# A change to a kernel

A Trainium2 kernel in raw Bass. Each change is traced through the code before it is run; then its result is given, and at the end why.

## The inputs

From the reference program:

~~~python
D_MODEL = 1024
BATCH = 1
SEQ = 512
DEPTH = 1
HEAD_DIM = 64
ROPE_THETA = 10000.0
RMS_EPS = 1e-6
NEG_INF = -1e30
BLOCK = 128
A_Q_HEADS = 8
A_KV_HEADS = 2
A_GROUP = A_Q_HEADS // A_KV_HEADS
WINDOW = 128
A_Q_WIDTH = A_Q_HEADS * HEAD_DIM
A_KV_WIDTH = A_KV_HEADS * HEAD_DIM
HY_WIDTH = D_MODEL // 2
HY_ORDER = 2
HY_DIRS = 2
HY_SHORT = 3
HY_BANDS = 16
HY_POS_DIM = 1 + 2 * HY_BANDS
HY_FILTER_HIDDEN = 64
HY_DECAY_TARGET = 1e-2
HY_FAST_PCT = 0.3
HY_SLOW_PCT = 1.5
C_HEADS = 4
C_WIDTH = C_HEADS * 2 * HEAD_DIM
N_BRANCH = 3
IN_SIZES = (A_Q_WIDTH, A_KV_WIDTH, A_KV_WIDTH, (HY_ORDER + 1) * HY_WIDTH, C_WIDTH, C_WIDTH, C_WIDTH, N_BRANCH * D_MODEL)
IN_COLS = sum(IN_SIZES)
IN_SPLITS = tuple(sum(IN_SIZES[:i + 1]) for i in range(len(IN_SIZES) - 1))
D_FF = -(-8 * D_MODEL // (3 * 256)) * 256
N_HEADS = D_MODEL // HEAD_DIM
N_FOX_HEADS = N_HEADS // 2
N_SB_HEADS = N_HEADS - N_FOX_HEADS
FOX_WIDTH = N_FOX_HEADS * HEAD_DIM
SB_WIDTH = N_SB_HEADS * HEAD_DIM
def setup_inputs(seed=0):
    out = dict(first_inputs(seed))
    for name, value in second_inputs(seed + 1).items():
        if name != "x":
            out[name + "_2"] = value
    return out
def setup_inputs(seed=0):
    import zlib
    import numpy as np
    out = dict(_drawn_inputs(seed))
    spreads = {}
    factors = {'sink_a': 8.0,
     'qn_a': 8.0,
     'kn_a': 8.0,
     'lam_q2': 2.769,
     'conv_b_2': 5.77,
     'subln_c': 3.019,
     'conv_b': 2.951,
     'filt_f1': 2.914,
     'filt_f2': 3.016,
     'fox_out_g_2': 3.291,
     'sb_out_g_2': 3.264,
     'ffn_norm_g_2': 2.796}
    for name, (base, spread) in spreads.items():
        noise = np.random.default_rng([zlib.crc32(name.encode()), seed]).standard_normal(out[name].shape)
        drawn = base * np.exp(spread * noise) if base else spread * noise
        out[name] = jnp.asarray(drawn.astype(out[name].dtype))
    for name, factor in factors.items():
        out[name] = (out[name] * factor).astype(out[name].dtype)
    return out
~~~

## The kernel

This version passes the check below. Parts that the changes do not touch are left out, as marked.

~~~python
import math
import numpy as np
import concourse.bass as bass
from concourse import mybir
F32 = mybir.dt.float32
F32R = mybir.dt.float32r
I32 = mybir.dt.int32
ALU = mybir.AluOpType
ACT = mybir.ActivationFunctionType
AX = mybir.AxisListType
S = 512
D = 1024
# ... lines 13 to 47 left out
def slot_table():
    table, offs, o = {}, [], 0
    for name, nk, n, mode in groups():
        first = len(offs)
        for _ in range(nk // 2):
# ... lines 53 to 77 left out
    def wait_ge(self, s, n):
        if n > self.had.get(id(s), 0):
            self.e.wait_ge(s, n)
            self.had[id(s)] = n
class Flow:
# ... lines 83 to 106 left out
    def pump(self, n=1):
        for _ in range(n):
# ... lines 109 to 117 left out
    done, bank, n, turn = {}, {}, 0, 0
# ... lines 119 to 122 left out
        bank[name] = 4 * turn if two else 7 if name == "fl" else 0
# ... lines 124 to 128 left out
def build(nc, d, out):
    B0 = 16512
    VEC, NV = vec_layout()
    TABLE, OFFS, _ = slot_table()
    RUN, PLACE, ORDER = run_order(TABLE)
# ... lines 134 to 146 left out
    SM = (NV * 4 + 31) // 32 * 32
    small = sb("small", 68 + SM / 1024, [128, 64])
    ones = sb("ones", 68 + (SM + 256) / 1024, [128, 128])
    assert SM + 256 + 512 <= 7 * 1024, NV
    ps = [nc.alloc_psum_tensor(f"ps{i}", [128, 512], F32) for i in range(8)]
    def col(name, i=0, n=1, p=128):
        o, _ = VEC[name]
# ... lines 154 to 249 left out
    in_vec, in_rest, in_z, in_w3, in_dec, in_tab, in_inv = (
        sem(n) for n in ("in_vec", "in_rest", "in_z", "in_w3", "in_dec", "in_tab", "in_inv"))
# ... lines 252 to 275 left out
    xT_tr, xT_tc, e_x, e_hi, e_lo, p_acc, q_mm, r_row, u_g, u_sr = (
        sem(n) for n in ("xT_tr", "xT_tc", "e_x", "e_hi", "e_lo", "p_acc", "q_mm", "r_row", "u_g", "u_sr"))
# ... lines 278 to 282 left out
    s_qk, s_z, s_ab, s_ln, s_sc, s_sum, s_tr, s_ev, s_pv = (
        sem(n) for n in ("s_qk", "s_z", "s_ab", "s_ln", "s_sc", "s_sum", "s_tr", "s_ev", "s_pv"))
    x_qk, x_mx, x_ex, x_tr, x_ea, x_ev, x_pv, x_nv = (
        sem(n) for n in ("x_qk", "x_mx", "x_ex", "x_tr", "x_ea", "x_ev", "x_pv", "x_nv"))
    o_c, o_sq, o_sc, o_tr, o_hi, o_lo = (sem(n) for n in ("o_c", "o_sq", "o_sc", "o_tr", "o_hi", "o_lo"))
    w_y, w_r, w_0, w_1 = (sem(n) for n in ("w_y", "w_r", "w_0", "w_1"))
    slot_end, own = {}, [0] * HL
    for nm, nk, cols, mode in RUN:
        first, n_s, _, _ = PLACE[nm]
# ... lines 292 to 322 left out
    def tensor_program(t):
        w, flow = Seen(t), Flow()
        free = [[] for _ in range(8)]
        nothing = lambda *_: None
        def take(b):
            for s, n in free[b]:
                w.wait_ge(s, n)
        def mm(o, l, r, first, last):
            return t.matmul(o, l, r, start=first, stop=last)
        def across(b, c, src):
            return t.transpose(ps[b][:, c * 128:(c + 1) * 128], src, ident)
        def group(name, act, ready, freed, rate=1, more=False, beside=None, last=True,
                  behind=None):
            first, n_s, n, mode = PLACE[name]
            for s, b, end in slots(flow, name, rate, nothing):
                i, bank = first + s, BANK[name] + b
                h = i % HL
                if b == 0:
                    w.wait_ge(lo_done[h], i // HL + 1)
                if s == 0 and not more:
                    take(bank)
                if s == 0 and beside:
                    beside(b, bank)
                for kk in range(2):
                    k = 2 * s + kk
                    ready(k, b)
                    ahi, alo = act(k)
                    if mode == "tok":
                        c0, c1 = kk * n, kk * n + n
                        rows = slice(b * 128, b * 128 + 128)
                        o = ps[bank][:, 0:n]
                        mm(o, ahi[:, rows], whi[h][:, c0:c1], s == 0 and kk == 0 and not (more or beside), False)
                        mm(o, ahi[:, rows], wlo[h][:, c0:c1], False, False)
                        op = mm(o, alo[:, rows], whi[h][:, c0:c1], False, last and end and kk == 1)
                    else:
                        c0 = kk * n + b * 128
                        o = ps[bank][:]
                        mm(o, whi[h][:, c0:c0 + 128], ahi, s == 0 and kk == 0 and not (more or beside), False)
                        mm(o, whi[h][:, c0:c0 + 128], alo, False, False)
                        op = mm(o, wlo[h][:, c0:c0 + 128], ahi, False, last and end and kk == 1)
                if end:
                    op.then_inc(blocks, 1)
                    reader = freed(b)
                    free[bank] = [reader] if reader else []
                elif b == (4 if mode == "tok" else n // 128) - 1:
                    op.then_inc(slot_read[h], 1)
                if behind:
                    behind(s, b)
        def hT(k):
            return hThi[:, k, :], hTlo[:, k, :]
        def h_ready(n):
            return (lambda k, b: w.wait_ge(e_lo, 8 * n - 8 + k + 1)) if n else (lambda k, b: w.wait_ge(n_lo, k + 1))
# ... lines 375 to 390 stand in the diff
                for i in range(4):
                    op = turned(4 + b, i)
                op.then_inc(n_tr, 1)
                free[4 + b] = [(n_lo, 4 + b + 1)]
        def x_turned():
            w.wait_ge(in_res, 16)
            for k in range(8):
                bank = 4 + k % 4
                take(bank)
                for i in range(4):
                    op = across(bank, i, x[:, i, k * 128:(k + 1) * 128])
                op.then_inc(xT_tr, 1)
                free[bank] = [(xT_tc, k + 1)]
                yield
        def token_squares(n, bank):
            w.wait_ge(p_acc, 17 * n - 1)
            take(bank)
            for i in range(4):
                op = mm(ps[bank][:, i:i + 1], sqs[:, i * 128:(i + 1) * 128], ones[:, 0:1], True, True)
            op.then_inc(q_mm, 1)
            free[bank] = [(r_row, 2 * n - 1)]
        def spread_roots(n, bank):
            w.wait_ge(p_acc, 17 * n + 1)
            take(bank)
            mm(ps[bank][:], ones[:], sqt[:], True, True).then_inc(q_mm, 1)
            free[bank] = [(r_row, 2 * n)]
        def filters():
            w.wait_ge(in_rest, 16)
            yield
            yield
            w.wait_ge(f_h, 1)
            take(7)
            for i in range(2):
                op = mm(ps[7][64 * i:64 * i + 64, :], col("w2", 0, 64, p=64), h1[:], True, True)
            op.then_inc(f_mlp, 1)
            free[7] = [(f_sin, 7)]
            yield
            yield
            w.wait_ge(f_h, 2)
            for o in range(2):
                w.wait_ge(f_ws, o + 2)
                for tt in range(4):
                    b = 4 + 2 * (tt % 2)
                    take(b)
                    take(b + 1)
                    for j in range(2):
                        rows = slice(64 * j, 64 * j + 64)
                        mm(ps[b + j][:], h2[rows, tt * 128:(tt + 1) * 128], w3[rows, 2 * o, :], True, True).then_inc(f_gen, 1)
# ... lines 439 to 441 left out
                for kt in range(2):
                    for odd in range(2):
                        for j, (tab, src) in enumerate(((cu, fs), (su, fd))):
# ... lines 445 to 447 left out
                            for t in range(2 * odd, 2 * odd + 2):
                                op = mm(ps[b][:], tab[:, t, kt * 128:(kt + 1) * 128], src[:, t, :], t % 2 == 0, t % 2 == 1)
# ... lines 450 to 454 left out
                for c in range(4):
                    op = mm(ps[6][:, c:c + 1], acc[:, c * 128:(c + 1) * 128], col("half"), True, True)
                op.then_inc(f_nrm, 1)
                free[6] = [(f_nv, 3 * o + 1)]
        def hyena():
            for o in range(2):
# ... lines 461 to 470 left out
                for f in range(4):
                    q = 4 * o + f
                    bp, bm = (4, 5) if f % 2 == 0 else (6, 7)
                    for bk, tab, s0 in ((bp, fwd[0], 0 if f < 2 else 2), (bm, fwd[1], 2 if f < 2 else 0)):
                        take(bk)
                        w.wait_ge(in_tab, 64)
                        for tt in range(2):
                            w.wait_ge(y_tk, 4 * o + s0 + tt + 1)
                            op = mm(ps[bk][:], tab[:, tt, f * 128:(f + 1) * 128], tok[:, s0 + tt, :], tt == 0, tt == 1)
# ... lines 480 to 483 left out
                for c in range(4):
                    q, b = 4 * o + c, 4 + c
                    take(b)
                    for o_, parts in ((ps[b][:, 0:256], ((U, 0, 0), (U, 0, 1), (W, 1, 2), (W, 1, 3))),
                                      (ps[b][:, 256:512], ((W, 1, 0), (W, 1, 1), (U, 0, 2), (U, 0, 3)))):
                        for i, (y, tb, f) in enumerate(parts):
                            w.wait_ge(y_fp, 2 * (4 * o + f) + 2)
                            op = mm(o_, y[:, f, c * 128:(c + 1) * 128], inv[tb][:, f, :], i == 0, i == 3)
# ... lines 492 to 508 left out
        def window():
            w.wait_ge(r_e, 8)
            def scores(u):
                n, h = w_units[u]
                k0, wd, _ = span_a(n)
                take(4)
                take(5)
                for i in range(2):
                    base = 64 * i
                    mm(ps[4 + i][:, 0:wd], qaT[base:base + 64, h, n * 128:(n + 1) * 128],
# ... lines 519 to 528 left out
            def values(u):
                n, h = w_units[u]
                k0, wd, _ = span_a(n)
# ... lines 532 to 534 left out
                for k in range(wd // 128):
                    for i in range(2):
                        op = mm(ps[7][64 * i:64 * i + 64, h * 128:(h + 1) * 128], va[:, k0 + k, 64 * i:64 * i + 64],
# ... lines 538 to 550 left out
        def differential():
            w.wait_ge(r_e, 16)
            w.wait_ge(vc_c, 4)
            def scores(u):
                n, h = c_units[u]
                for c in range(2):
                    take(4 + c)
                    mm(ps[4 + c][:], qcT[64 * c:64 * c + 64, h, n * 128:(n + 1) * 128], kcT[64 * c:64 * c + 64, h, :],
# ... lines 559 to 567 left out
            def values(u):
# ... lines 569 to 572 left out
                for k in range(4):
                    op = mm(ps[7][:, h * 128:(h + 1) * 128], PTc[u % 3][:, k * 128:(k + 1) * 128],
# ... lines 575 to 609 left out
        def out_norm_piece(q, k):
            w.wait_ge(o_sc, 3 * q + 3)
            across(6, 3, W5[5][:, k * 128:(k + 1) * 128]).then_inc(o_tr, 1)
            return o_lo, 4 * q + k + 1
        def stick():
            w.wait_ge(qk_c, 8)
            def scores(u):
                n, wd = s_units[u][0], 128 * (s_units[u][0] + 1)
                for i in range(2):
                    take(4 + i)
                    base, j = 64 * i, s_units[u][1] // 2
                    mm(ps[4 + i][:, 0:wd], sqT[base:base + 64, j, n * 128:(n + 1) * 128], skT[base:base + 64, j, 0:wd], True, False)
                w.wait_ge(s_mk, 2)
                for i in range(2):
                    mm(ps[4 + i][:, n * 128:wd], identR[:], mkR[:], False, True).then_inc(s_qk, 1)
                    free[4 + i] = [(s_z, u + i + 1)]
            def turn(u):
# ... lines 627 to 630 left out
                if u >= 12 and u % 8 > 3:
                    read.append(out_norm_piece(u // 8 - 1, u % 8 - 4))
# ... lines 633 to 636 left out
            def values(u):
# ... lines 638 to 642 left out
                for k in range(n + 1):
                    op = mm(ps[7][:, h * 64:(h + 1) * 64], PT2[u % 2][:, k * 128:(k + 1) * 128], sv[:, k, h * 64:(h + 1) * 64],
# ... lines 645 to 657 left out
        def fox():
            def scores(u):
                n, h = pairs[u]
                wd = 128 * (n + 1)
                w.wait_ge(qk_c, 16)
                for i in range(2):
                    b = score_bank(u + i)
                    take(b)
                    mm(ps[b][:, 0:wd], Qf[64 * i:64 * i + 64, h // 2, n * 128:(n + 1) * 128], Kf[64 * i:64 * i + 64, h // 2, 0:wd],
                       True, False)
                w.wait_ge(s_mk, 3)
                for i in range(2):
                    b = score_bank(u + i)
                    mm(ps[b][:, n * 128:wd], identR[:], mkR[:], False, True).then_inc(x_qk, 1)
                    free[b] = [(x_mx, u + i + 1)]
            def turn(u):
                wd, b = 128 * (pairs[u][0] + 1), 4 + u % 2
                w.wait_ge(x_ex, u + 1)
                take(b)
                for k in range(wd // 128):
                    op = across(b, k, Tf[u % 6][:, k * 128:(k + 1) * 128])
                op.then_inc(x_tr, 1)
                free[b] = [(x_ea if u % 2 else x_ev, u // 2 + 1)]
            def values(u):
                n, h = pairs[u]
                b = 6 if n > 1 else 7
                w.wait_ge(x_ea if u % 2 else x_ev, u // 2 + 1)
                w.wait_ge(fv_c, 4)
                if h == 0:
                    take(b)
                for k in range(n + 1):
                    op = mm(ps[b][:, h * 64:(h + 1) * 64], PTf[u % 4][:, k * 128:(k + 1) * 128], fv[:, k, h * 64:(h + 1) * 64],
                            k == 0, k == n)
                op.then_inc(x_pv, 1)
                if h == 7:
                    free[b] = [(x_nv, 2 * (13, 15, 29, 31).index(u) + 2)]
            for u in range(38):
                while u == 3 and not fox_go:
                    yield
                if u < 32 and u % 2 == 0:
                    scores(u)
                if 3 <= u < 35:
                    turn(u - 3)
                if u in (7, 22, 26):
                    out_norm_turn({7: 3, 22: 4, 26: 5}[u], 3)
                if 5 <= u < 37:
                    values(u - 5)
# ... lines 705 to 711 stand in the diff
            group("hy%d" % g, hT, h_ready(0), lambda b: (cv_v, 2 * (4 * g + b) + 2), 2, behind=None if g else norm_rest)
        for half in range(2):
            group("gB%d" % half, hT, h_ready(0), lambda b: (g_t, 4 * half + b + 1), 2)
        flow.drain()
        def four_steps():
            for _ in range(4):
                yield
        flow.beside.append(four_steps())
        rotary_group("qa", 0, 4, 2)
        flow.drain()
        rotary_group("kva", 1, 1)
        rotary_group("qc", 2, 4)
        rotary_group("kc", 3, 4)
        for half in range(2):
            group("bB%d" % half, lambda k: (obhi[:, k, :], oblo[:, k, :]), lambda k, b: w.wait_ge(ob_lo, 4),
                  lambda b: (b_v, 4 * half + b + 1), 2)
        flow.beside.append(window())
        group("vc", hT, h_ready(0), lambda b: (vc_c, b + 1), 3)
        flow.flush()
        for half in range(2):
            group("gA%d" % half, hT, h_ready(0), lambda b: (g_t, 8 + 4 * half + b + 1), 4 - half)
        flow.drain()
        flow.beside.append(differential())
        for half in range(2):
            group("bA%d" % half, lambda k: (oahi[:, k, :], oalo[:, k, :]), lambda k, b: w.wait_ge(oa_lo, 4),
                  lambda b: (b_v, 8 + 4 * half + b + 1), 2)
        for half in range(2):
            group("gC%d" % half, hT, h_ready(0), lambda b: (g_t, 16 + 4 * half + b + 1), 2)
        flow.drain()
        flow.beside.append(x_turned())
        for half in range(2):
            group("bC%d" % half, lambda k: (ochi[:, k, :], oclo[:, k, :]), lambda k, b: w.wait_ge(oc_lo, 4),
                  lambda b: (b_v, 16 + 4 * half + b + 1), 2)
        flow.drain()
        residual("wo%d", 1, lambda k: (mhi[:, k, :], mlo[:, k, :]), lambda k, b: w.wait_ge(m_lo, k + 1))
        flow.later(2, lambda: token_squares(1, 0))
        flow.later(3, lambda: spread_roots(1, 1))
        for j in range(11):
            group("up%d" % j, hT, h_ready(1), lambda b: (u_g, 2 * j + b + 1) if b < 2 else (u_m, 2 * j + b - 1))
        flow.flush()
        residual("dn%d", 2, lambda k: (achi[:, k, :], aclo[:, k, :]), lambda k, b: w.wait_ge(u_lo, k + 1))
        flow.later(2, lambda: token_squares(2, 4))
        flow.later(3, lambda: spread_roots(2, 5))
        group("sq", hT, h_ready(2), lambda b: (qk_c, b + 1))
        group("sk", hT, h_ready(2), lambda b: (qk_c, 4 + b + 1))
        group("fl", hT, h_ready(2), lambda b: (fl_v, 1))
# ... lines 758 to 781 left out
    def vector_program(v):
# ... lines 783 to 941 left out
        def rope_tables():
            cosv, sinv = (col(n, 0, 256).rearrange("p (t d) -> p t d", t=4) for n in ("cos", "sin"))
            for gi, nm in enumerate(("qna", "kna", "qnc", "knc")):
                o, _ = VEC[nm]
# ... lines 946 to 989 left out
        def window():
# ... lines 991 to 993 left out
            def lowest(u):
                n, h = w_units[u]
                _, wd, m0 = span_a(n)
# ... lines 997 to 1031 left out
                if half and b % 2:
                    w.wait_ge(b_v, 16 + k + 1)
                    w.wait_ge(b_p, k + 1)
                    v.tensor_tensor(m, m, gt, ALU.add).then_inc(b_d, 1)
                def low():
                    w.wait_ge(m_hi, k + 1)
                    v.scalar_tensor_tensor(mlo[:, k, :], m, 0.5, mhi[:, k, :].bitcast(F32), ALU.mult, ALU.subtract).then_inc(m_lo, 1)
                flow.later(1, low)
            return evac
        def differential():
            w.wait_ge(l_v, 4)
            def highest(u):
                o = 24 + 16 * (u % 4)
                for c in range(2):
                    oo = o + 8 * c
                    w.wait_ge(c_qk, 2 * u + c + 1)
                    v.tensor_reduce(st[:, oo:oo + 1], ps[4 + c][:], AX.X, ALU.max).then_inc(c_mx, 1)
                    w.wait_ge(c_mx, 4 * u + 2 * c + 1)
                    v.tensor_scalar(st[:, oo + 1:oo + 2], st[:, oo:oo + 1], -0.125, None, ALU.mult).then_inc(c_mx, 1)
            def combine(u):
                n, h = c_units[u]
                o, P0, P1 = 24 + 16 * (u % 4), Pc[2 * (u % 3)], Pc[2 * (u % 3) + 1]
                c = 16 + 4 * (n % 2) + h
                w.wait_ge(c_ex, 2 * u + 2)
                v.reciprocal(st[:, o + 3:o + 4], st[:, o + 10:o + 11]).then_inc(c_cb, 1)
                w.wait_ge(c_cb, 4 * u + 1)
                v.scalar_tensor_tensor(st[:, o + 4:o + 5], st[:, o + 3:o + 4], lam, st[:, o + 2:o + 3], ALU.mult,
                                       ALU.mult).then_inc(c_cb, 1)
                v.reciprocal(st[:, c:c + 1], st[:, o + 2:o + 3]).then_inc(c_cb, 1)
                w.wait_ge(c_cb, 4 * u + 3)
                v.scalar_tensor_tensor(P0[:], P1[:], st[:, o + 4:o + 5], P0[:], ALU.mult, ALU.add).then_inc(c_cb, 1)
            def scaled_out(n):
                c = 16 + 4 * (n % 2)
                w.wait_ge(c_pv, 4 * n + 4)
                w.wait_ge(c_cb, 16 * n + 16)
                if n:
                    w.wait_ge(c_ot, n)
                v.tensor_tensor(heads(ocs[:], 4), heads(ps[7][:], 4), st[:, c:c + 4].unsqueeze(2).to_broadcast([128, 4, 128]),
                                ALU.mult).then_inc(c_oc, 1)
            def squares(n):
                w.wait_ge(c_sq, n + 1)
                if n:
                    w.wait_ge(c_rn, 4 * n)
                v.tensor_reduce(st[:, 100:104], heads(oc[:], 4), AX.X, ALU.add).then_inc(c_ss, 1)
            def low(n):
                w.wait_ge(oc_hi, n + 1)
                v.scalar_tensor_tensor(oclo[:, :, n * 128:(n + 1) * 128], ps[6][:].rearrange("p (j t) -> p j t", j=4),
# ... lines 1079 to 1088 stand in the diff
                    squares((u - 7) // 4)
                if 3 <= u < 19 and (u - 3) % 4 == 3:
                    scaled_out((u - 3) // 4)
                yield
        def residual(names, n, gain):
            def low(f):
                w.wait_ge(e_hi, 8 * (n - 1) + f + 1)
                v.scalar_tensor_tensor(hTlo[:, f, :], xT[:, f, :], col(gain, f), hThi[:, f, :].bitcast(F32), ALU.mult,
                                       ALU.subtract).then_inc(e_lo, 1)
            for half in range(2):
                def evac(b, p, done):
                    f = 4 * half + b
                    w.wait_ge(blocks, done)
                    if n == 1:
                        w.wait_ge(xT_tc, f + 1)
                    v.tensor_tensor(xT[:, f, :], p[:], xT[:, f, :], ALU.add).then_inc(e_x, 1)
                    if f:
                        low(f - 1)
                group(names % half, evac)
            low(7)
        def taps(j, b):
            c, q, dst, t = 2 * j + b % 2 + 22 * (b // 2), 4 * j + b, ft[4 * (j % 2) + b], vt[b]
            w.wait_ge(v_a, q + 1)
            v.scalar_tensor_tensor(dst[:, 1:S], t[:, 0:S - 1], col("cw2", 44 + c), dst[:, 1:S], ALU.mult, ALU.add).then_inc(v_v, 1)
            w.wait_ge(v_v, 2 * q + 1)
            v.scalar_tensor_tensor(dst[:, 2:S], t[:, 0:S - 2], col("cw2", c), dst[:, 2:S], ALU.mult, ALU.add).then_inc(v_v, 1)
        def ffn(tag, n):
            for j in range(11):
                def plain(b, p, done):
                    f = 2 * j + b % 2
                    w.wait_ge(blocks, done)
                    if b < 2:
                        w.wait_ge(r_row, 2)
                        if j >= 2:
                            w.wait_ge(u_lo, f - 3)
                        v.tensor_tensor(ft[4 * (j % 2) + b][:], p[:], R1[:], ALU.mult).then_inc(u_g, 1)
                        return
                    g = ft[4 * (j % 2) + b - 2]
                    w.wait_ge(u_sr, f + 1)
                    v.tensor_tensor(g[:], g[:], p[:], ALU.mult).then_inc(u_m, 1)
                    w.wait_ge(u_hi, f + 1)
                    v.tensor_tensor(aclo[:, f, :], g[:], achi[:, f, :].bitcast(F32), ALU.subtract).then_inc(u_lo, 1)
                def conved(b, p, done):
                    f, i, q = 2 * j + b % 2, 4 * (j % 2) + b, 4 * j + b
                    dst, t = ft[i], vt[b]
                    w.wait_ge(blocks, done)
                    w.wait_ge(r_row, 6)
# ... lines 1136 to 1150 left out
                        w.wait_ge(u_hi, 22 + f + 1)
                        v.tensor_tensor(aclo[:, f, :], g[:], achi[:, f, :].bitcast(F32), ALU.subtract).then_inc(u_lo, 1)
                    flow.later(b - 1, tail)
                group("%s%d" % (tag, j), conved if n == 3 else plain)
            flow.flush()
        def out_norm_low(q, j0, gname, bank):
            n = (3, 0, 2, 1)[q % 4]
            w.wait_ge(o_hi, out_count(q))
            for k in range(4):
                op = v.scalar_tensor_tensor(olo[:, j0 + k, n * 128:(n + 1) * 128], ps[bank][:, k * 128:(k + 1) * 128], col(gname, k),
                                            ohi[:, j0 + k, n * 128:(n + 1) * 128].bitcast(F32), ALU.mult, ALU.subtract)
            op.then_inc(o_lo, 1)
        def out_norm_piece(q, k):
            n = (3, 0, 2)[q]
            w.wait_ge(o_hi, 4 * q + k + 1)
            v.scalar_tensor_tensor(olo[:, k, n * 128:(n + 1) * 128], ps[6][:, 384:512], col("gsb", k),
                                   ohi[:, k, n * 128:(n + 1) * 128].bitcast(F32), ALU.mult, ALU.subtract).then_inc(o_lo, 1)
        def forget(b, p, done):
            z, e_, m_, s_ = (W5[i][0:8, :] for i in (4, 1, 5, 3))
            w.wait_ge(blocks, done)
            v.tensor_tensor(z, p[0:8, :], R2[0:8, :], ALU.mult).then_inc(fl_v, 1)
            w.wait_ge(fl_v, 1)
            v.tensor_scalar(z, z, col("fb", p=8), None, ALU.add).then_inc(fl_v, 1)
            w.wait_ge(fl_v, 2)
            v.tensor_scalar(m_, z, 0.0, None, ALU.min).then_inc(fl_v, 1)
            w.wait_ge(fl_v, 3)
            w.wait_ge(fl_a, 3)
            v.tensor_tensor_scan(s_, m_, e_, 0.0, ALU.add, ALU.subtract).then_inc(fl_v, 1)
            w.wait_ge(fl_v, 4)
            v.tensor_scalar(m_, s_, -8.0, None, ALU.mult).then_inc(fl_v, 1)
        def stick():
            def parts(u):
                wd = 128 * (s_units[u][0] + 1)
                z, L, nr = zb[u % 3], Lb[u % 5], W5[u % 3]
                w.wait_ge(s_z, u + 1)
                if u >= 5:
                    w.wait_ge(s_tr, u - 4)
                v.tensor_scalar(L[:, 0:wd].bitcast(I32), z[:, 0:wd].bitcast(I32), 0x7FFFFFFF, None, ALU.bitwise_and).then_inc(s_ab, 1)
                v.tensor_scalar(nr[:, 0:wd], z[:, 0:wd], -1.0, 0.0, ALU.mult, ALU.min).then_inc(s_ab, 1)
            def sums(u):
                wd = 128 * (s_units[u][0] + 1)
                L, nr = Lb[u % 5], W5[u % 3]
                w.wait_ge(s_ab, 2 * u + 2)
                w.wait_ge(s_ln, 2 * u + 2)
                v.tensor_tensor_scan(nr[:, 0:wd][:, ::-1], nr[:, 0:wd][:, ::-1], L[:, 0:wd][:, ::-1], 0.0, ALU.add,
                                     ALU.subtract).then_inc(s_sc, 1)
# ... lines 1197 to 1206 stand in the diff
        fox_go = []
        def fox():
            w.wait_ge(s_qk, 32)
            v.tensor_copy(mkR[:], mk[:, 384:512]).then_inc(s_mk, 1)
            w.wait_ge(s_pv, 32)
            def lowest(u):
                n, h = pairs[u]
                wd, c = 128 * (n + 1), u % 6
                T, p = Tf[u % 6], ps[score_bank(u)]
                w.wait_ge(x_qk, u + 1)
                w.wait_ge(in_late, 16)
                if u >= 6:
                    w.wait_ge(x_tr, u - 5)
                v.tensor_tensor_reduce(T[:, 0:wd], p[:, 0:wd], Fb[:, h, 0:wd], -0.125, 3e38, ALU.add, ALU.min,
                                       st2[:, c:c + 1]).then_inc(x_mx, 1)
            def evac(u):
                wd = 128 * (pairs[u][0] + 1)
                w.wait_ge(x_tr, u + 1)
                if u >= 4:
                    w.wait_ge(x_pv, u - 3)
                v.tensor_copy(PTf[u % 4][:, 0:wd], ps[4 + u % 2][:, 0:wd]).then_inc(x_ev, 1)
            def shares(q, n):
                u = (13, 15, 29, 31)[q]
                c, b = 48 + 8 * n, 6 if n > 1 else 7
                w.wait_ge(x_ex, u + 1)
                if q:
                    w.wait_ge(x_nv, 2 * q)
                v.reciprocal(st2[:, 40:48], st2[:, c:c + 8]).then_inc(x_nv, 1)
                w.wait_ge(x_nv, 2 * q + 1)
                w.wait_ge(x_pv, u + 1)
                w.wait_ge(o_sc, 3 * (4 + q))
                w.wait_ge(o_sq, 4 + q)
                v.tensor_tensor(heads(W5[3][:], 8), heads(ps[b][:], 8), st2[:, 40:48].unsqueeze(2).to_broadcast([128, 8, 64]),
                                ALU.mult).then_inc(x_nv, 1)
            for u in range(38):
                while u == 3 and not fox_go:
                    yield
                if u < 32:
                    lowest(u)
                if 3 <= u < 35 and (u - 3) % 2 == 0:
                    evac(u - 3)
                if u == 8:
                    out_norm_low(3, 0, "gsb", 3)
                if u in (23, 27):
                    out_norm_low(4 + u // 27, 4, "gfox", 3)
                if u - 5 in (13, 15, 29, 31):
# ... lines 1253 to 1264 left out
        w.wait_ge(in_vec, 16)
# ... lines 1266 to 1341 left out
            v.tensor_scalar(small[:, b:b + 1], small[:, 48 + 2 * b:49 + 2 * b], 1.0 / D, EPS, ALU.mult, ALU.add).then_inc(n_rs, 1)
        def second_half(b, p, done):
            w.wait_ge(n_sq, 8 + b + 1)
            w.wait_ge(n_rs, 8 + b + 1)
            v.tensor_scalar(small[:, 4 + b:5 + b], small[:, 49 + 2 * b:50 + 2 * b], 1.0 / D, small[:, b:b + 1], ALU.mult,
                            ALU.add).then_inc(n_rs, 1)
            if b:
                right(b - 1)
        def right(b):
            w.wait_ge(w_r, b + 1)
            v.scalar_tensor_tensor(ys[:, 2 * b + 1, :], ps[BANK["vd1"] + b][:], small[:, 8 + b:9 + b], fg[:, 512:1024], ALU.mult,
                                   ALU.mult).then_inc(w_1, 1)
        group("vd0", first_half)
        group("vd1", second_half)
        right(3)
    def scalar_program(a):
        w, flow = Seen(a), Flow()
        state = [0]
        def split(upto):
            while state[0] < min(upto, n_slots):
                i = state[0]
                h = i % HL
                w.wait_ge(raw_in[h], 16 * (i // RAW + 1))
                if i >= HL:
                    w.wait_ge(*slot_end[i - HL])
                a.activation(whi[h][:, 0:width(i)], wraw[h][:, 0:width(i)], ACT.Copy).then_inc(hi_done[h], 1)
                state[0] += 1
        def group(name, evac, rate=1, behind=None):
            for s, b, end in slots(flow, name, rate, split):
                if end:
                    evac(b, ps[BANK[name] + b], DONE[name] + b + 1)
                if behind:
                    behind(s, b)
        def squares(i):
            if i:
                w.wait_ge(n_sq, i)
            a.activation(junk1[0][:], x1[:, i, 0:512], ACT.Square, scale=1 / math.sqrt(D),
                         accum_out=small[:, 48 + 2 * i:49 + 2 * i]).then_inc(n_sq, 1)
        def normed(k):
            w.wait_ge(n_tr, k + 1)
            a.activation(hThi[:, k, :], ps[4 + k % 4][:], ACT.Copy, scale=col("g1", k)).then_inc(n_hi, 1)
        def norm_rest(s, b):
            if s == 0:
                normed(4 + b)
        def filters():
            w.wait_ge(in_rest, 16)
# ... lines 1388 to 1396 stand in the diff
            yield
            for o in range(2):
                for tt in range(4):
                    for j, src in enumerate((fs, fd)):
                        i, q = 2 * (tt % 2) + j, 8 * o + 2 * tt + j
                        w.wait_ge(f_td, q + 1)
                        if tt == 2:
                            w.wait_ge(f_acc, 7 * o + 1)
                        elif tt == 3:
                            w.wait_ge(f_acc, 7 * o + 2 + j)
                        elif o:
                            w.wait_ge(f_acc, 7)
                        a.activation(sq[i][:], src[:, tt, :], ACT.Square).then_inc(f_sq, 1)
                        if tt == 0 and j == 1:
                            w.wait_ge(f_sq, 9 * o + 2)
                            a.activation(sq[1][0:1, :], sq[0][0:1, :], ACT.Copy).then_inc(f_sq, 1)
                    yield
                for kt in range(2):
                    for j in range(2):
                        q = 4 * o + 2 * kt + j
                        w.wait_ge(f_dft, 8 * o + 4 * kt + j + 1)
                        if q >= 2:
                            w.wait_ge(f_cc, 2 * q - 2)
                        a.activation(et[j][:], ps[4 + j][:], ACT.Copy).then_inc(f_et, 1)
                    yield
        def hyena():
            for o in range(2):
                yield
                for tt in range(4):
                    w.wait_ge(y_tr, 4 * o + tt + 1)
                    a.activation(tok[:, tt, :], ps[4 + tt][:], ACT.Copy).then_inc(y_tk, 1)
                yield
                for f in range(4):
                    yield
                for c in range(4):
                    q = 4 * o + c
                    if o == 0:
                        w.wait_ge(cv_v, 2 * c + 2)
                        w.wait_ge(f_cc, 16)
                    else:
                        w.wait_ge(y_iz, 5 * c + 5)
                    if q >= 2:
                        w.wait_ge(y_iz, 5 * (q - 2) + 5)
                    a.activation(dv[c % 2][:], uT[o][:, c, :], ACT.Copy, scale=col("hd", q)).then_inc(y_z, 1)
                    if o == 1:
                        w.wait_ge(y_iz, 5 * q + 5)
# ... lines 1443 to 1602 left out
            flow.flush()
        def copied(dst, signal):
            def evac(b, p, done):
                w.wait_ge(blocks, done)
                w.wait_ge(p_acc, 34)
                if dst is fv:
                    w.wait_ge(qk_c, 16)
                a.activation(dst[:, b, :], p[:], ACT.Copy, scale=small[:, 8 + b:9 + b]).then_inc(signal, 1)
            return evac
        def forget(b, p, done):
            z, e_ = W5[4][0:8, :], W5[1][0:8, :]
            w.wait_ge(fl_v, 2)
            a.activation(e_, z, ACT.Abs).then_inc(fl_a, 1)
            w.wait_ge(fl_a, 1)
            a.activation(e_, e_, ACT.Exp, scale=-1.0).then_inc(fl_a, 1)
            w.wait_ge(fl_a, 2)
            a.activation(e_, e_, ACT.Ln, bias=col("one", p=8)).then_inc(fl_a, 1)
        def out_norm_square(q):
            a.activation(W5[4][:], W5[3][:], ACT.Square, accum_out=st2[:, 80:81]).then_inc(o_sq, 1)
        def out_norm_high(q, j0, gname, bank):
            n = (3, 0, 2, 1)[q % 4]
            w.wait_ge(o_tr, out_count(q))
            for k in range(4):
                op = a.activation(ohi[:, j0 + k, n * 128:(n + 1) * 128], ps[bank][:, k * 128:(k + 1) * 128], ACT.Copy,
                                  scale=col(gname, k))
            op.then_inc(o_hi, 1)
        def out_norm_piece(q, k):
            n = (3, 0, 2)[q]
            w.wait_ge(o_tr, 4 * q + k + 1)
            a.activation(ohi[:, k, n * 128:(n + 1) * 128], ps[6][:, 384:512], ACT.Copy, scale=col("gsb", k)).then_inc(o_hi, 1)
        def stick():
            def copy(u):
                wd = 128 * (s_units[u][0] + 1)
                w.wait_ge(s_qk, u + 1)
                if u >= 3:
                    w.wait_ge(s_sum, u - 2)
                a.activation(zb[u % 3][:, 0:wd], ps[4 + u % 2][:, 0:wd], ACT.Copy).then_inc(s_z, 1)
            def logs(u):
                L, wd = Lb[u % 5], 128 * (s_units[u][0] + 1)
                w.wait_ge(s_ab, 2 * u + 1)
                a.activation(L[:, 0:wd], L[:, 0:wd], ACT.Exp, scale=-1.0).then_inc(s_ln, 1)
                w.wait_ge(s_ln, 2 * u + 1)
                a.activation(L[:, 0:wd], L[:, 0:wd], ACT.Ln, bias=col("one")).then_inc(s_ln, 1)
            def weights(u):
                wd = 128 * (s_units[u][0] + 1)
                w.wait_ge(s_tr, u + 1)
                if u >= 2:
# ... lines 1650 to 1659 stand in the diff
                    logs(u - 1)
                if u >= 5 and (u - 5) % 8 == 7:
                    q = (u - 5) // 8
                    w.wait_ge(s_pv, u - 4)
                    w.wait_ge(fl_d, 16)
                    if q:
                        w.wait_ge(o_sc, 3 * q)
                    a.activation(W5[3][:], ps[7][:], ACT.Copy).then_inc(o_c, 1)
                    w.wait_ge(o_c, q + 1)
                    out_norm_square(q)
                yield
        fox_go = []
        def fox():
            def shares(u):
                n, h = pairs[u]
                T, c, wd = Tf[u % 6], u % 6, 128 * (n + 1)
                w.wait_ge(x_mx, u + 1)
                a.activation(T[:, 0:wd], T[:, 0:wd], ACT.Exp, bias=st2[:, c:c + 1], scale=-1.0,
                             accum_out=st2[:, 48 + 8 * n + h:49 + 8 * n + h]).then_inc(x_ex, 1)
            def evac(u):
                wd = 128 * (pairs[u][0] + 1)
                w.wait_ge(x_tr, u + 1)
                if u >= 4:
                    w.wait_ge(x_pv, u - 3)
                a.activation(PTf[u % 4][:, 0:wd], ps[4 + u % 2][:, 0:wd], ACT.Copy).then_inc(x_ea, 1)
            for u in range(38):
                while u == 3 and not fox_go:
                    yield
                if u < 32:
                    shares(u)
                if 3 <= u < 35 and (u - 3) % 2:
                    evac(u - 3)
                if u == 7:
                    out_norm_high(3, 0, "gsb", 3)
                if u in (22, 26):
                    out_norm_high(4 + u // 26, 4, "gfox", 3)
                if u - 5 in (13, 15, 29, 31):
                    q = (13, 15, 29, 31).index(u - 5)
                    w.wait_ge(x_nv, 2 * q + 2)
                    out_norm_square(4 + q)
                yield
            flow.later(1, lambda: out_norm_high(6, 4, "gfox", 3))
            flow.later(2, lambda: out_norm_high(7, 4, "gfox", 3))
        none = lambda b, p, done: None
        def four_steps():
            for _ in range(4):
                yield
        a.preload_act_table_set("trig_and_small")
        w.wait_ge(in_vec, 16)
# ... lines 1709 to 1779 left out
    def gpsimd_program(g):
        w, flow = Seen(g), Flow()
        nothing = lambda *_: None
        def group(name, evac, rate=1):
            for _, b, end in slots(flow, name, rate, nothing):
# ... lines 1785 to 1877 left out
        def residual(names, n):
            for half in range(2):
                def evac(b):
                    f = 4 * half + b
                    w.wait_ge(e_x, 8 * (n - 1) + f + 1)
                    if f == 0:
                        if n > 1:
                            w.wait_ge(q_mm, 2 * n - 2)
                        g.tensor_tensor(sqs[:], xT[:, 0, :], xT[:, 0, :], ALU.mult).then_inc(p_acc, 1)
                        return
                    w.wait_ge(p_acc, 17 * n - 16 + 2 * f - 1)
                    g.tensor_tensor(sqt[:], xT[:, f, :], xT[:, f, :], ALU.mult).then_inc(p_acc, 1)
                    w.wait_ge(p_acc, 17 * n - 16 + 2 * f)
                    g.tensor_tensor(sqs[:], sqs[:], sqt[:], ALU.add).then_inc(p_acc, 1)
                group(names % half, evac)
        def spread(n):
            w.wait_ge(r_row, 2 * n - 1)
            g.tensor_tensor(small[:, 8:12], small[:, 12:16], col("mhalf", 0, 4), ALU.pow).then_inc(p_acc, 1)
            w.wait_ge(p_acc, 17 * n)
            g.tensor_tensor(sqt[:].rearrange("p (i t) -> p i t", i=4), ident.unsqueeze(1).to_broadcast([128, 4, 128]),
                            small[:, 8:12].unsqueeze(2).to_broadcast([128, 4, 128]), ALU.mult).then_inc(p_acc, 1)
# ... lines 1899 to 1931 left out
        def four_steps():
            for _ in range(4):
                yield
        g.memset(ones[:], 1.0).then_inc(p_acc, 1)
        w.wait_ge(in_vec, 16)
# ... lines 1937 to 1998 left out
    def sync_program(s):
# ... lines 2000 to 2007 left out
        s.dma_start(vec[:, 0:276], d["vec"][:, 0:276]).then_inc(in_vec, 16)
# ... lines 2009 to 2033 left out
        w.wait_ge(p_acc, 35)
# ... lines 2035 to 2049 left out
    with nc.Block() as block:
        @block.sync
        def _(e):
            sync_program(e)
        @block.tensor
        def _(e):
            tensor_program(e)
        @block.vector
        def _(e):
            vector_program(e)
        @block.scalar
        def _(e):
            scalar_program(e)
        @block.gpsimd
        def _(e):
# ... lines 2065 to 2097 left out
def _layout(inp):
# ... lines 2099 to 2101 left out
    VEC, NV = vec_layout()
# ... lines 2103 to 2137 left out
    def pack(name, w):
        first, n_s, n, _ = TABLE[name]
# ... lines 2140 to 2187 left out
~~~

## The check

Each version is built for the chip and then run in the instruction-level simulator with its race detector on. The run must end, and the outputs must be finite and agree with the reference within bounds. A version can fail by a data race, a semaphore race, a deadlock, NaN or inf, wrong values, a read of memory that it has not written, or a refusal by the build. The simulator fills memory that was never written with NaN and refuses most reads of bytes that still belong to an earlier tile.

## Change 1, to the kernel above

~~~diff
--- before.py
+++ after.py
@@ -375,16 +375,24 @@
         def turned(k, i):
             w.wait_ge(n_row, i + 1)
             return across(4 + k % 4, i, x1[:, i, k * 128:(k + 1) * 128])
+        def busy(n):
+            for _ in range(n):
+                mm(ps[0][:, 0:128], ones[:], ones[:], True, True)
         def norm():
+            w.wait_ge(p_acc, 1)
+            busy(18)
+            w.wait_ge(in_vec, 16)
             for i in range(3):
                 for k in range(4):
                     turned(k, i)
+                busy((3, 2, 3)[i])
             for k in range(4):
                 turned(k, 3).then_inc(n_tr, 1)
                 free[4 + k] = [(n_lo, k + 1)]
             w.wait_ge(in_z, 16)
             mm(ps[3][0:64, :], col("w1", 0, 64, p=33), zT[:], True, True).then_inc(f_mlp, 1)
             free[3] = [(f_sin, 1)]
+            busy(2)
         def norm_rest(s, b):
             if s == 0:
                 take(4 + b)
@@ -705,7 +713,6 @@
                 yield
             flow.later(1, lambda: out_norm_turn(6, 3))
             flow.later(2, lambda: out_norm_turn(7, 3))
-        w.wait_ge(in_vec, 16)
         norm()
         flow.beside += [filters(), hyena()]
         for g in range(3):
@@ -1079,10 +1086,10 @@
                                        col("subln"), ochi[:, :, n * 128:(n + 1) * 128].bitcast(F32), ALU.mult,
                                        ALU.subtract).then_inc(oc_lo, 1)
             for u in range(22):
+                if u < 16:
+                    highest(u)
                 if 1 <= u <= 16:
                     combine(u - 1)
-                if u < 16:
-                    highest(u)
                 if u >= 9 and u % 4 == 1:
                     low((u - 9) // 4)
                 if u >= 7 and u % 4 == 3:
@@ -1197,10 +1204,10 @@
                 w.wait_ge(s_sc, u + 1)
                 v.tensor_tensor(L[:, 0:wd], zb[u % 3][:, 0:wd], nr[:, 0:wd], ALU.add).then_inc(s_sum, 1)
             for u in range(37):
+                if 16 <= u < 36 and u % 8 < 4:
+                    out_norm_piece(u // 8 - 2, u % 8)
                 if 2 <= u < 34:
                     sums(u - 2)
-                if 16 <= u < 36 and u % 8 < 4:
-                    out_norm_piece(u // 8 - 2, u % 8)
                 if u < 32:
                     parts(u)
                 yield
@@ -1388,9 +1395,9 @@
             w.wait_ge(f_sin, 6)
             a.activation(h1[:], ma[3][0:64, :], ACT.Sin).then_inc(f_h, 1)
             yield
-            yield
             w.wait_ge(f_sin, 12)
             a.activation(h2[:], ma[3][:], ACT.Sin).then_inc(f_h, 1)
+            yield
             yield
             w.wait_ge(l_v, 2)
             a.activation(small[:, 38:40], small[:, 36:38], ACT.Exp).then_inc(l_e, 1)
@@ -1650,10 +1657,10 @@
                     w.wait_ge(s_pv, u - 1)
                 a.activation(PT2[u % 2][:, 0:wd], ps[6][:, 0:wd], ACT.Exp).then_inc(s_ev, 1)
             for u in range(37):
+                if 16 <= u < 36 and u % 8 < 4:
+                    out_norm_piece(u // 8 - 2, u % 8)
                 if 4 <= u < 36:
                     weights(u - 4)
-                if 16 <= u < 36 and u % 8 < 4:
-                    out_norm_piece(u // 8 - 2, u % 8)
                 if u < 32:
                     copy(u)
                 if 1 <= u <= 32:
~~~

### Trace

1. Hunks in order.
- Tensor `norm`: adds `busy(n)`, which writes `ps[0][:, 0:128]` from `ones`. Adds a wait `p_acc` 1, bursts of 18, 3, 2, 3 and 2, and moves `in_vec` 16 inside.
- Tensor main: drops the `in_vec` wait before `norm()`.
- Vector `differential`: `highest(u)` goes before `combine(u-1)`; `st`, `c_mx`, `c_cb`, banks 4 and 5.
- Vector `stick`: `out_norm_piece` goes before `sums`; bank 6, `olo`, `o_hi`, `o_lo`.
- Scalar `filters`: one `yield` moves after `h2`; `f_sin`, `f_h`.
- Scalar `stick`: `out_norm_piece` goes before `weights`; bank 6, `o_tr`, `o_hi`, `s_tr`, `s_ev`.

2. Is `ones` written before the first `busy`? `g.memset(ones[:], 1.0).then_inc(p_acc, 1)` is GpSimd's first increment, and the count fits `p_acc` 17n-1: 1 + 15 = 16 for n = 1. Value 1 therefore names the memset. `ones` against `ones` is F32 [128,128] in SBUF with PSUM output, already used as an operand in `spread_roots`.

3. Does bank 0 collide with a reader? Before the first group the printed tensor work uses banks 4 to 7 and 3. Group hy0 starts bank 0 on the same engine with start=True at s = 0, kk = 0, and matmuls complete in program order. The tuple index runs over i = 0, 1, 2. `ident`, in `vec`, is first read by `turned`, after the moved `in_vec` wait. This hunk holds.

4. `differential`, u = 0: `highest(0)` only. u = 5: `highest(5)` writes `st` from column 40 and `combine(4)` uses column 24. The earlier user of column 40 is unit 1, and `combine(3)` has already waited for `c_ex` 8, past unit 1's exp. u = 16: only `combine(15)`. Could `highest(u)` block `combine(u-1)` for ever? It needs scores(u), whose banks are released by lines 559-567, left out, as is the place of the turn. Nothing printed makes a cycle.

5. `filters`: scalar now waits `f_sin` 12 one step earlier. The tensor MLP matmul needs `f_h` 1, incremented before that wait. Whether enough weight splits are ahead depends on `slots`, left out; no cycle can be shown.

6. `stick`, order of counts. At vector step 16, `out_norm_piece(0,0)` waits `o_hi` 1, which needs scalar `o_tr` 1, which tensor issues in `turn(12)`. That turn needs the sum of unit 12, made at vector step 14. `sums(14)` coming later is not needed for it. At steps 17 to 19 the same margin of two units remains. No deadlock here.

7. `stick`, bank 6 on scalar. Before the change, step 16 ran `weights(12)`, with `s_tr` 13, and then the piece. So the piece's read of `ps[6][:, 384:512]` came after all transposes of turn 12. Now the piece waits only for `o_tr` 1. In tensor `turn`, `read.append(out_norm_piece(...))` issues `across(6, 3, ...).then_inc(o_tr, 1)`. Are the turn's own transposes before or after it? Lines 627-630 and 633-636 are left out, so that order is not read directly; the second half is therefore checked without it.

8. Scalar step 16 now: piece reads bank 6, increments `o_hi` to 1, then `weights(12)` waits `s_tr` 13 and reads `ps[6][:, 0:128]`. Vector step 16: `w.wait_ge(o_hi, 1)`, then `scalar_tensor_tensor` reads `ps[6][:, 384:512]`. What orders the two reads? Before, `weights(12)` preceded the `o_hi` increment on scalar's FIFO. Now the wait for `o_hi` covers nothing of `weights(12)`, and `weights` waits for neither `o_lo` nor any vector event after `o_hi`. `s_tr` 13 comes from tensor. The release of bank 6 through `o_lo` and `s_ev` guards only tensor's next write. So ScalarE and VectorE can read the same bank and quadrants together.

9. Do disjoint columns save it? The Trainium skill's PSUM page says that two engines on one bank and quadrant collide even at different columns, reads against reads included, and readers mostly get wrong data. Both instructions cover 128 partitions, so all four quadrants are shared. It recurs at u = 17, 18, 19, then 24 to 27 and 32 to 35. If the transposes follow the piece in `turn`, the early scalar read also meets TensorE writes to bank 6.

10. Ranking: the busy matmuls, the `differential` swap and the `filters` yield show no fault in printed lines. The moved scalar piece removes the order that kept bank 6 to one engine at a time. The forecast is a PSUM bank conflict on bank 6 at stick step 16. The remaining doubt is whether the detector counts disjoint columns of one bank, and what the left-out lines add.

Verdict before the run: it fails with a data race (chance of passing: 36 in 100).

### Result

The version failed with a data race.

~~~text
PsumBankConflict: PSUM bank conflict (core 0): Activation READ(ps6) and the earlier PE WRITE(ps6) both use PSUM bank 6, partitions 0-31, and nothing orders them: the earlier instruction is PE instruction #4660 and engine Activation is only synchronized with PE instructions through #4659.
Prior Instruction I-6152 :  PE Matmult out=[dt.float32@ps6_set:[[512, 128], [1, 128]]] in=[dt.float32@vec_60_set:[[1576, 128], [1, 128]], dt.float32@Lb2_202_set:[[512, 128], [1, 128]]] start_tensor_calc=True stop_tensor_calc=True is_transpose=True tile_size=(128, 128) tile_position=(0, 0)  update:S[s_tr]++1
Current Instruction I-13224 : ACT Activation wait:S[o_tr]>=1 out=[dt.float32r@ohi_182_set+384:[[4096, 128], [1, 128]]] in=[dt.float32@ps6_set+384:[[512, 128], [1, 128]], 0, dt.float32@vec_60_set+360:[[1576, 128], [1, 1]], 0] func=ActivationFunctionType.Copy  update:S[o_hi]++1
~~~

## Trying a fix

Steps 7 and 9 found it: I-13224, waiting only for o_tr 1, reads ps6 while transpose I-6152 (PE #4660, s_tr) is unordered; synchronization ends at #4659. An added s_tr wait would leave step 8's reads unordered. Moving scalar's piece behind weights supplies both orders.

~~~diff
--- before.py
+++ after.py
@@ -1658,8 +1658,8 @@
                 a.activation(PT2[u % 2][:, 0:wd], ps[6][:, 0:wd], ACT.Exp).then_inc(s_ev, 1)
             for u in range(37):
+                if 4 <= u < 36:
+                    weights(u - 4)
                 if 16 <= u < 36 and u % 8 < 4:
                     out_norm_piece(u // 8 - 2, u % 8)
-                if 4 <= u < 36:
-                    weights(u - 4)
                 if u < 32:
                     copy(u)
~~~

At step 16 `weights(12)` waits for `s_tr` 13 before scalar's piece reads bank 6, and its own read precedes `o_hi` 1, on which VectorE waits. VectorE's earlier piece needs the sum of unit 12, already made at step 14, so no cycle appears. The other moved lines stay; the run had already reached the stick phase. A later fault hidden by this one is the small remaining risk. Chance of passing: 91 in 100.

The patched version passed the check.

The patched version was not run on a chip; the pass confirms that the reported pair is ordered again. The patch cures the fault and gives up only the piece-before-`weights` order on ScalarE, one of six hunks. Waits on `s_tr` before ScalarE's piece and on `s_ev` before VectorE's piece were another possible mend, not run. The forecast's "no cycle appears" rests partly on left-out tensor lines. No hunk was tested alone.

## Why change 1 failed

The rule that decides is the message's: two engines on one PSUM bank and partitions need an order, whatever their columns. The Trainium skill's PSUM page states the same for the chip, with an error raised and mostly wrong data read; a chip would be harmed when the two overlap in time. Before the change, `w.wait_ge(s_tr, u + 1)` in `weights` stood ahead of the piece on ScalarE's queue and covered it.

The trace in hindsight. The forecast was right. Step 7 decided it. Steps 7 and 9 left open whether the turn's transposes follow the piece's; the message places the `s_tr` transpose beyond what `o_tr` covers. Step 8 put the ScalarE with VectorE read pair first; the reported pair is the PE write that step 9 named conditionally. The read pair is not reported; in the patched version `weights(12)` is again ahead of the `o_hi` increment, so that order is back. Step 8's remark on how bank 6 is released rested on left-out lines. The doubt in step 10 about disjoint columns is settled: the checker compares bank and partitions.

To carry over. When two reads of one PSUM bank are swapped on an engine, check whether the one now first relied on the other's semaphore wait, and test every access by another engine, read or write, to the same bank and partition quadrants, whatever its columns.
